# A change to a kernel

A Trainium2 kernel in raw Bass. Each change is traced through the code before it is run; then its result is given, and at the end why.

## The inputs

From the reference program:

~~~python
D_MODEL = 1024
BATCH = 1
SEQ = 512
DEPTH = 1
CHUNK = 64
Q_BLOCK = 2 * CHUNK
MIX_WIDTH = D_MODEL
POOL_WIDTH = MIX_WIDTH // 2
POOL_WINDOWS = (2, 4, 8, 16)
POOL_GROUP = POOL_WIDTH // len(POOL_WINDOWS)
ATTN_WIDTH = MIX_WIDTH - POOL_WIDTH
ATTN_HEADS = 8
HEAD_DIM = ATTN_WIDTH // ATTN_HEADS
IN_WIDTH = POOL_WIDTH + 3 * ATTN_WIDTH + ATTN_HEADS
PEER_HEADS = 8
PEER_KEYS = 128
PEER_EXPERTS = PEER_KEYS * PEER_KEYS
PEER_QUERY = 256
PEER_TOPK = 16
PEER_TOKEN_BLOCK = 128
EPS = 1e-6
kernel_name = "hybrid_pool_fox_peer_block"
_drawn_inputs = setup_inputs
def setup_inputs(seed: int = 0) -> dict:
    key = jax.random.key(seed)
    ks = jax.random.split(key, 16)
    f32 = jnp.float32
    nrm = lambda k, shape, s: jax.random.normal(k, shape, f32) * s
    return {
        "x": jax.random.normal(ks[0], (BATCH, SEQ, D_MODEL), f32),
        "norm1_g": 1.0 + nrm(ks[1], (DEPTH, D_MODEL), 0.02),
        "w_in": nrm(ks[2], (DEPTH, D_MODEL, IN_WIDTH), D_MODEL ** -0.5),
        "b_forget": jax.random.uniform(ks[3], (DEPTH, ATTN_HEADS), f32, 1.0, 4.0),
        "q_norm_g": 1.0 + nrm(ks[4], (DEPTH, ATTN_HEADS, HEAD_DIM), 0.02),
        "k_norm_g": 1.0 + nrm(ks[5], (DEPTH, ATTN_HEADS, HEAD_DIM), 0.02),
        "w_pool": nrm(ks[6], (DEPTH, len(POOL_WINDOWS), POOL_GROUP, POOL_GROUP), POOL_GROUP ** -0.5),
        "pool_scale": 1.0 + nrm(ks[7], (DEPTH, POOL_WIDTH), 0.02),
        "w_out": nrm(ks[8], (DEPTH, MIX_WIDTH, D_MODEL), MIX_WIDTH ** -0.5),
        "norm2_g": 1.0 + nrm(ks[9], (DEPTH, D_MODEL), 0.02),
        "w_query": nrm(ks[10], (DEPTH, D_MODEL, PEER_HEADS * PEER_QUERY), D_MODEL ** -0.5),
        "peer_sub_keys": nrm(ks[11], (DEPTH, 2, PEER_KEYS, PEER_QUERY // 2), (PEER_QUERY // 2) ** -0.5),
        "expert_u": nrm(ks[12], (DEPTH, PEER_EXPERTS, D_MODEL), D_MODEL ** -0.5),
        "expert_v": nrm(ks[13], (DEPTH, PEER_EXPERTS, D_MODEL), PEER_HEADS ** -0.5),
    }
def setup_inputs(seed=0):
    import zlib
    import numpy as np
    out = dict(_drawn_inputs(seed))
    spreads = {}
    factors = {'q_norm_g': 17.762, 'k_norm_g': 17.301, 'pool_scale': 8.341, 'norm2_g': 12.949}
    for name, (base, spread) in spreads.items():
        noise = np.random.default_rng([zlib.crc32(name.encode()), seed]).standard_normal(out[name].shape)
        drawn = base * np.exp(spread * noise) if base else spread * noise
        out[name] = __import__('jax').numpy.asarray(drawn.astype(out[name].dtype))
    for name, factor in factors.items():
        out[name] = (out[name] * factor).astype(out[name].dtype)
    return out
~~~

## The kernel

This version passes the check below. Parts that the changes do not touch are left out, as marked.

~~~python
import concourse.bass as bass
from concourse import mybir
from contextlib import ExitStack
F32 = mybir.dt.float32
F32R = mybir.dt.float32r
U32 = mybir.dt.uint32
BF16 = mybir.dt.bfloat16
ALU = mybir.AluOpType
ACT = mybir.ActivationFunctionType
AX = mybir.AxisListType
P = 128
T = 512
D = 1024
KD = D // P
TB = T // P
HEADS, DH = 8, 64
WINDOWS = (2, 4, 8, 16)
PH = 8
TOPK = 16
NKEY = 128
NCH = 128
PAD = 16
EPS = 1e-6
LOWEST = -3.0e38
VALUES = (0, 1, 2, 3)
F_W, F_LOW = 4, 32
QK_W = tuple(range(5, 13))
POOL_W, OUT_W, EARLY_W = 13, 17, 25
UP_EARLY = 4
NQ = 2 * PH
QUERY_W = EARLY_W + UP_EARLY
UP_W = QUERY_W + NQ
V_W = UP_W + NCH - UP_EARLY
END_W = V_W + NCH
RAW, SPLIT = 3, 4
FIRST = P
DT = T - FIRST
DB = DT // P
ROWS = 8
PICKS = PH * TOPK
FEW = 32
AT = DT - FEW
DOTS = FEW + PICKS
GROUP = 4
GROUPS = DT // GROUP
HALF = 64
HALVES = DT // HALF
KEPT = 2
SENT = HALVES - KEPT
HALF_GROUPS = HALF // GROUP
QUAD = 4
QUADS = NCH // QUAD
LOADS = 3
VRAW = 7
UNITS = ((3, 0), (0, 0), (3, 1), (0, 1), (1, 0), (1, 1), (2, 0), (2, 1))
DOTS_OF = {(3, 1): (2, 1, 2, 1), (0, 1): (2, 3, 2, 3), (1, 0): (2, 2, 2, 2), (1, 1): (2, 2, 2, 2),
           (2, 0): (2, 2, 3, 3), (2, 1): (3, 2, 3, 2)}
UPS_RETR, UPS_SOFT, UPS_GATE = 60, 6, 48
UP_SOFT = UP_EARLY + UPS_RETR
UP_GATE = UP_SOFT + UPS_SOFT
UP_REST = UP_GATE + UPS_GATE
CHUNK_GROUPS = GROUPS // UPS_GATE
TAIL_W = UP_W + UP_REST - UP_EARLY
UPS_FEW = 36
MOVE_QUERY, MOVE_UP, FEW_GELU = 11, 8, 40
ROWS_AT, ROWS_AGAIN = (-1, 4, 12), 41
DOTS_RETR = FEW + 20
DOTS_WAIT, DOTS_SOFT = 5, 11
DOTS_GATE = DOTS_RETR + DOTS_SOFT
GATE_DOTS, GATE_ROWS = 86, 86
DOTS_LATE = 6
SPLITS_ON_POOL = True
PIECES = 8
LINE = 512
LEFT_EDGE = 2176
C_ID, C_MASK, C_IOTA, C_BLOCK, C_ONES, C_CNT = 0, 128, 256, 384, 512, 640
N_CONST = 704
G1, G2, QG, KG, PS, BF = 0, 8, 16, 20, 24, 28
N_VEC = 128
def program(nc, xvT, wst, consts, w_pool, keysT, uT, u, v, out):
    g_dram = nc.dram_tensor("gates_dram", (SENT, P, NCH, HALF), F32, kind="Internal").ap()
    a_dram = nc.dram_tensor("a_dram", (NCH // 2, P, 2, AT), F32, kind="Internal").ap()
    f_dram = nc.dram_tensor("forget_dram", (HEADS, T), F32, kind="Internal").ap()
    v_rows = v.rearrange("c p n -> (c p) n")
    xT = xvT[:, N_VEC:].rearrange("p (k t) -> p k t", t=T)
    ctx = ExitStack()
    with ctx:
        def sb(name, shape, dt=F32, where=ctx, side=None):
            return where.enter_context(nc.sbuf_tensor(name, shape, dt, side=side))
        def sem(name):
            return ctx.enter_context(nc.semaphore(name))
        cst = sb("cst", [P, N_CONST])
        sb("to_line", [P, (-LEFT_EDGE // 4 - N_CONST) % (LINE // 4)])
        keys = sb("keys", [P, 2, NKEY])
        identr = sb("identr", [P, P], F32R)
        edge = ExitStack()
        edges = sb("edges", [P, 120], F32, edge, "right")
        rmin = edges[:, 0:2 * TB].rearrange("p (b o) -> p b o", o=2)
        rsum = edges[:, 2 * TB:4 * TB].rearrange("p (b o) -> p b o", o=2)
        dense = ExitStack()
        xv = sb("xv", [P, N_VEC + KD * T], F32, dense, "right")
        vec, x = xv[:, 0:N_VEC], xv[:, N_VEC:].rearrange("p (k t) -> p k t", t=T)
        hh = sb("hh", [P, KD, T], F32R, dense, "right")
        hl = sb("hl", [P, KD, T], F32R, dense, "right")
        dense.close()
        late = ExitStack()
        xraw = sb("xraw", [P, VRAW - RAW, D], F32, late, "right")
        gt = [sb(f"gt{i}", [P, SENT, QUAD * HALF], F32, late, "right") for i in (1, 2)]
        wf = [sb(f"wf{i}", [P, QUAD, AT], F32, late, "right") for i in (1, 2)]
        Wh = [sb("Wh1", [P, QUAD, DT], F32R, late, "right")]
        Wl = [sb("Wl1", [P, QUAD, DT], F32R, late, "right")]
        raw = sb("raw", [P, RAW, D])
        wh = sb("wh", [P, SPLIT, D], F32R)
# ... lines 114 to 145 left out
        few.close()
        picked = sb("picked", [P, ROWS, D], where=ups)
        picks = sb("picks", [P, PICKS], U32, ups)
        pick_a = sb("pick_a", [P, PICKS], where=ups)
# ... lines 150 to 154 left out
        gates.close()
        gt.insert(0, sb("gt0", [P, SENT, QUAD * HALF], where=ups))
        wf.insert(0, sb("wf0", [P, QUAD, AT], where=ups))
        Wh.insert(0, sb("Wh0", [P, QUAD, DT], F32R, ups))
        Wl.insert(0, sb("Wl0", [P, QUAD, DT], F32R, ups))
        ups.close()
        retr = ExitStack()
        sc = sb("sc", [P, NQ, TB, NKEY], where=retr)
        qh = sb("qh", [P, 2, T], where=retr)
        sc2 = sb("sc2", [P, 4, NKEY], where=retr)
        kv = sb("kv", [P, 8, TOPK], where=retr)
        ku = sb("ku", [P, 8, TOPK], U32, where=retr)
        cand = sb("cand", [P, 4, TOPK, TOPK], where=retr)
        cand2 = sb("cand2", [P, 4, TOPK * TOPK], where=retr)
        pos = sb("pos", [P, 4, TOPK], U32, where=retr)
        ab = sb("ab", [P, 2, 4, TOPK], U32, where=retr)
        hit = sb("hit", [P, 2, 4, TOPK, TOPK], where=retr)
        best = sb("best", [P, TB, PH, TOPK], where=retr)
        ge = sb("ge", [P, TB, PH, TOPK], where=retr)
        gs = sb("gs", [P, TB, PH], where=retr)
        gr = sb("gr", [P, TB, PH], where=retr)
        listed = sb("listed", [P, PICKS], U32, retr)
        moved = sb("moved", [P, FEW], U32, retr)
        few_a = sb("few_a", [P, 2, FEW], where=retr)
        retr.close()
        y = gbuf[:, 0, :, :].rearrange("p c t -> p (c t)")
        low = [ctx.enter_context(nc.psum_tensor(f"bank{i}", [P, T], F32)) for i in range(6)]
        wide = ctx.enter_context(nc.psum_tensor("wide", [P, 2 * T], F32))
        bank = low + [wide[:, 0:T], wide[:, T:2 * T]]
        H_BANKS = (0, 3)
        GP = 2
        SS, PV = 2, 3
        S_BANK, PT_BANK = 4, 6
        GATE_BANK, IOTA_BANK = 4, 5
        LIST_BANK = 2
# ... lines 190 to 232 left out
        picks_ready, rows_t_ready = sem("picks_ready"), sem("rows_t_ready")
        row_in = [sem(f"row_in{i}") for i in range(ROWS)]
        dots_done, pick_gelu, pick_ready = sem("dots_done"), sem("pick_gelu"), sem("pick_ready")
        first_init, first_added = sem("first_init"), sem("first_added")
        x_free = sem("x_free")
        gt_in = [sem(f"gt_in{i}") for i in range(LOADS)]
        at_in = [sem(f"at_in{i}") for i in range(LOADS)]
        wf_ready, W_hi, W_lo = sem("wf_ready"), sem("W_hi"), sem("W_lo")
        v_lo = sem("v_lo")
# ... lines 242 to 244 left out
        FREE_BANKS = 2
        BLOCKS = {1: (0, 1), 2: (2,), 3: (3,)}
        PIECES_OF = {1: ((0, 0), (0, 1), (1, 1)), 2: ((0, 2), (1, 2), (2, 2)), 3: ((0, 3), (1, 3), (2, 3), (3, 3))}
# ... lines 248 to 262 left out
        def sums(i):
            return [(5, "ss", i), (6, "norm", i)]
        stages = [("norm1", 0, [])] + [("proj", n, []) for n in VALUES]
        stages += [("proj", F_W, []), ("columns", 0, []), ("proj", QK_W[0], []), ("proj", QK_W[1], sums(0))]
        stages += [("proj", QK_W[2], sums(1)), ("proj", QK_W[3], [(3, "parts", 2)])]
        stages += pair(0, QK_W[4]) + pair(1, QK_W[6]) + pair(2, POOL_W) + pair(3, POOL_W + 2)
        stages += [("begin", OUT_W, []), ("turn", (3, 3), []), ("mean", 3, [])]
        stages += [("begin", OUT_W + 1, []), ("poolmix", 2, []), ("pv", 3, [])]
        stages += [("proj", OUT_W, [(7, "poolmix", 3)])] + [("proj", OUT_W + m, []) for m in range(1, KD)]
        stages += [("norm2", 0, []), ("early", 0, [])]
        in_turn = [s for what, i, inner in stages for s in [(w, j) for _, w, j in inner] + [(what, i)]]
        def kind(n):
            return ("f" if n == F_W else "v" if n in VALUES else "qk" if n in QK_W else "pool" if n < OUT_W
                    else "out")
        def z_of(n):
            return QK_W.index(n) if n in QK_W else n - POOL_W + len(QK_W)
        def bank_of(n):
            return n % 2
        def taken(n):
            return {"f": (f_taken, 1), "out": (x1_ready, n - OUT_W + 1)}.get(kind(n)) or (zc_ready, z_of(n) + 1)
        BEGUN, LEFT = (4, 5, 6), (0, 1, 7, 2, 3)
        SQ_QK, SQ_OUT = KD, 2 * KD
        POOL_HI = tuple(range(QK_W[4] + 3, OUT_W + 3)) if SPLITS_ON_POOL else ()
        def made_hi(n):
            return n + 1 - sum(m <= n for m in POOL_HI)
        def block_of(c, b, o):
            return 2 * TB * c + 2 * b + o
        def turned(c, r, o):
            return 6 * c + 2 * (r - 1) + o + 1
        def saved(c, r, o):
            return 8 * c + (2 * (o + 1) if r == 1 else 2 * r + o + 1)
        def a_of(j):
            return act_a[:, (j // 2) % 2, j % 2, :]
        def done_up(j):
            return j - UP_EARLY + NQ + 1
        def by_dve(n):
            return (n - V_W) % QUAD == QUAD - 1 if n >= V_W else n >= TAIL_W and (n - TAIL_W) % 2 == 1
        def low_done(n):
            return v_lo if by_dve(n) else w_lo, sum(by_dve(m) == by_dve(n) for m in range(n + 1))
        def raw_of(n):
            s = (n - V_W) % VRAW
            return raw[:, n % RAW, :] if n < V_W else raw[:, (V_W + s) % RAW, :] if s < RAW else xraw[:, s - RAW, :]
        def landed(n):
            c = n - V_W
            return (raw_in[n % RAW], 16 * (n // RAW + 1)) if n < V_W else (v_in[c % VRAW], 16 * (c // VRAW + 1))
        def rows_after(n):
            c, gate, rest = n - UP_W, UP_GATE - UP_EARLY, UP_REST - UP_EARLY
            first = FEW + ROWS + gate - ROWS_AGAIN
            tail = DOTS - first - GATE_ROWS
            def beside(j):
                if j < ROWS:
                    return ROWS_AT[0] + j // 2
                if j < FEW // 2:
                    return ROWS_AT[1] + j - ROWS
                if j < FEW + ROWS:
                    return ROWS_AT[2] + j - FEW // 2
                return ROWS_AGAIN + j - FEW - ROWS
            retr = [j for j in range(first) if c == beside(j)]
            gates = [first + i for i in range(GATE_ROWS) if c == gate + i * UPS_GATE // GATE_ROWS]
            last = [first + GATE_ROWS + i for i in range(tail) if c == rest + i * (NCH - UP_REST - 1) // tail]
            downs = [DOTS + i for i in range(PICKS) if n == (V_W + i - 2 if i >= ROWS else V_W - 2 + i // 2)]
            return retr + gates + last + downs
        def row_in_x(k):
            return (in_x[k // 2] if k else in_row), 16
        def few_gates(q):
            return gbuf[:, KEPT - 1, QUAD * q:QUAD * q + QUAD, HALF - FEW:HALF]
        block = ctx.enter_context(nc.Block())
        @block.sync
        def _(sp):
            def load_x(i):
                sp.dma_start(x[:, 2 * i:2 * i + 2, :], xT[:, 2 * i:2 * i + 2, :]).then_inc(in_x[i], 16)
            def load_first():
                sp.dma_start(raw[:, 0, 0:T], wst[0][:, 0:T]).then_inc(in_half, 16)
                sp.dma_start(xv[:, 0:N_VEC + T], xvT[:, 0:N_VEC + T]).then_inc(in_row, 16)
                sp.dma_start(raw[:, 0, T:], wst[0][:, T:]).then_inc(raw_in[0], 16)
                sp.dma_start(x[:, 1, :], xT[:, 1, :]).then_inc(in_x[0], 16)
                load_x(1)
            def load_quad(q):
                s, chunks = q % LOADS, slice(QUAD * q, QUAD * q + QUAD)
                if q == 0:
                    sp.wait_ge(oh_used, GROUPS)
                    for half in range(2):
                        sp.wait_ge(gp_stored[half], 16 * PIECES * (SENT // 2))
                elif q < LOADS:
                    sp.wait_ge(w_used, V_W)
                else:
                    sp.wait_ge(W_lo, 2 * (q - LOADS + 1))
                sp.dma_start(gt[s][:, :, :], g_dram[:, :, chunks, :].rearrange("h p c t -> p h (c t)"))\
                  .then_inc(gt_in[s], 16)
                for j in range(2):
                    sp.wait_ge(a_out[j], 16 * (q + 1))
                sp.dma_start(wf[s][:, :, :].rearrange("p (g c) t -> p g (c t)", g=2),
                             a_dram[2 * q:2 * q + 2].rearrange("g p c t -> p g (c t)")).then_inc(at_in[s], 16)
            def weights(n):
                if n < EARLY_W:
                    return wst[n]
                if n < QUERY_W:
                    return uT[n - EARLY_W]
                if n < UP_W:
                    return wst[EARLY_W + n - QUERY_W]
                return uT[UP_EARLY + n - UP_W] if n < V_W else v[n - V_W]
            load_first()
            for n in range(1, END_W):
                if n == 4:
                    sp.dma_start(wp[:, :, :], w_pool).then_inc(in_pool, 16)
                    sp.dma_start(keys[:, :, :], keysT).then_inc(in_keys, 16)
                c = n - V_W
                for q in range(QUADS):
                    if c == (-4, 3, 5)[q] if q < LOADS else c == QUAD * q - 6:
                        load_quad(q)
                if RAW <= c < VRAW:
                    sp.wait_ge(x_free, 1)
                elif c >= VRAW:
                    sp.wait_ge(*low_done(n - VRAW))
                elif n >= RAW:
                    sp.wait_ge(*low_done(n - RAW))
                sp.dma_start(raw_of(n), weights(n)).then_inc(landed(n)[0], 16)
                if n in (1, 2):
                    load_x(n + 1)
                if n == 2:
                    sp.dma_start(cst[:, :], consts).then_inc(in_consts, 16)
            sp.wait_ge(dve_copied, 1)
            sp.dma_start(out[0], y[:, 0:D]).then_inc(stored, 16)
            for b in range(DB - 1):
                sp.wait_ge(dve_copied, b + 2)
                sp.wait_ge(act_copied, b + 1)
                sp.dma_start(out[1 + b], y[:, (1 + b) * D:(2 + b) * D]).then_inc(stored, 16)
            sp.wait_ge(dve_copied, DB + 1)
            sp.dma_start(out[DB][:, 0:T], y[:, DB * D:DB * D + T]).then_inc(stored, 16)
            sp.wait_ge(act_copied, DB)
            sp.dma_start(out[DB][:, T:D], y[:, DB * D + T:(DB + 1) * D]).then_inc(stored, 16)
            sp.wait_ge(stored, 16 * (TB + 1))
        @block.gpsimd
        def _(pool):
            for n in range(END_W):
                if n == 0:
                    pool.wait_ge(half_hi, 1)
                    pool.tensor_tensor(wl[:, 0, 0:T], raw[:, 0, 0:T], wh[:, 0, 0:T].bitcast(F32), ALU.subtract)\
                        .then_inc(half_lo, 1)
                    pool.wait_ge(half_lo, 1)
                    pool.wait_ge(early_lo, 1)
                    pool.sem_inc(w_lo, 1)
                elif n == 1:
                    pool.wait_ge(early_lo, 3)
                    pool.sem_inc(w_lo, 1)
                elif n == F_W:
                    of_raw, of_hi, of_lo = (a[:, s, :].rearrange("p (k m) -> p k m", k=KD)
                                            for a, s in ((raw, n % RAW), (wh, n % SPLIT), (wl, n % SPLIT)))
                    heads = slice(F_LOW, F_LOW + HEADS)
                    pool.wait_ge(w_hi, made_hi(n))
                    pool.tensor_copy(of_lo[:, :, 0:HEADS], of_hi[:, :, heads].bitcast(F32)).then_inc(f_split, 1)
                    pool.wait_ge(f_split, 1)
                    pool.tensor_tensor(of_lo[:, :, heads], of_raw[:, :, heads], of_hi[:, :, heads].bitcast(F32),
                                       ALU.subtract).then_inc(w_lo, 1)
                elif not by_dve(n):
# ... lines 418 to 431 left out
                for j in rows_after(n):
                    if j in (0, FEW // 2):
                        pool.wait_ge(moved_in, 16 * (P // FEW) * (1 if j == 0 else 2))
                        pool.wait_ge(rows_t_ready, 1)
                    elif j == FEW:
                        pool.wait_ge(picks_ready, 1)
                    if j >= DOTS + ROWS:
                        pool.wait_ge(first_added, j - DOTS - ROWS + 1)
                    elif j >= ROWS:
                        pool.wait_ge(dots_done, j - ROWS + 1)
                    at = moved[:, j:j + 1] if j < FEW else picks[:, (j - FEW) % PICKS:(j - FEW) % PICKS + 1]
                    pool.indirect_dma_start(out=picked[:, j % ROWS, :], out_offset=None, in_=u if j < DOTS else v_rows,
                                            in_offset=bass.IndirectOffsetOnAxis(ap=at, axis=0))\
                        .then_inc(row_in[j % ROWS], 16)
        @block.scalar
        def _(act):
            split = 0
            def hi_to(last):
                nonlocal split
                while split <= min(last, END_W - 1):
                    n, split = split, split + 1
                    if n in POOL_HI:
                        continue
                    act.wait_ge(*landed(n))
                    if n >= SPLIT:
                        act.wait_ge(w_used, n - SPLIT + 1)
                    part = slice(T, D) if n < 2 else slice(0, D)
                    act.activation(wh[:, n % SPLIT, part], raw_of(n)[:, part], ACT.Copy).then_inc(w_hi, 1)
            def square(i, src):
                if i >= 3:
                    act.wait_ge(sq_used, i - 2)
                act.activation(sq[:, i % 3, :], src, ACT.Square).then_inc(sq_ready, 1)
            def forget(h):
                act.dma_start(nf[:, h % 2, :], f_dram[h:h + 1, :].broadcast_to([P, T])).then_inc(nf_in[h % 2], 16)
            act.preload_act_table_set("natural_log_exp_and_others")
            roots = 0
            for what, i in in_turn:
                if what == "norm1":
# ... lines 470 to 475 left out
                    for k in range(KD):
# ... lines 477 to 479 left out
                        if k == 2:
                            act.wait_ge(*landed(1))
                            act.activation(wh[:, 1, 0:T], raw[:, 1, 0:T], ACT.Copy).then_inc(half_hi, 1)
                            hi_to(1)
                        square(k, x[:, k, :])
                        if k in (0, 3, 5):
                            hi_to((k + 1) // 2)
                elif what == "proj":
                    n = i
                    if n >= 2 and kind(n) != "qk":
                        hi_to(n + 3)
                    if kind(n) == "f":
                        act.wait_ge(w_used, F_W + 1)
# ... lines 493 to 501 left out
                    elif kind(n) in ("qk", "pool"):
# ... lines 503 to 511 left out
                        if kind(n) == "qk":
                            hi_to(n + 3)
                        if n == QK_W[0]:
                            act.wait_ge(f_done, 1)
# ... lines 516 to 566 left out
                if what == "norm1":
                    hi_to(SPLIT)
                if what in ("norm1", "ss", "norm2"):
                    act.wait_ge(var_ready, roots + 1)
# ... lines 571 to 576 left out
                if what == "norm1":
                    hi_to(SPLIT + 1)
                if what == "norm2":
                    for k in range(KD):
# ... lines 581 to 583 left out
                        if k in (0, 3, 6):
                            hi_to(EARLY_W + 3 + k // 3)
                        act.activation(hh[:, k, :], bank[H_BANKS[k % 2]][:, :], ACT.Copy).then_inc(h_hi, 1)
                if what == "early":
                    for j in range(UP_EARLY):
                        act.wait_ge(early_scaled, j + 1)
                        act.activation(a_of(j), bank[S_BANK + j][:, 0:AT], ACT.Gelu).then_inc(early_done, 1)
                        hi_to(EARLY_W + j + SPLIT)
                        if j % 2:
                            act.wait_ge(early_done, j + 1)
# ... lines 594 to 598 left out
            for whole, part in ((hh, few_h), (hl, few_l)):
                act.activation(part.rearrange("p k (q t) -> p k q t", t=FEW),
                               whole[:, :, T - FEW:T].bitcast(F32).unsqueeze(2).broadcast_to([P, KD, P // FEW, FEW]),
                               ACT.Copy).then_inc(few_copied, 1)
            def save_scores(k):
                act.wait_ge(sc_prod, k + 1)
                act.activation(sc[:, k, :, :].rearrange("p b k -> p (b k)"), bank[S_BANK + k % 2][:, :], ACT.Copy)\
                   .then_inc(sc_saved, 1)
            def move_list(half):
                act.wait_ge(listed_ready, half + 1)
                size = FEW // 2
                for q in range(P // FEW):
                    first = PICKS // 2 * half + size * q
                    act.dma_start(moved[FEW * q:FEW * (q + 1), size * half:size * (half + 1)],
                                  listed[P - FEW:P, first:first + size]).then_inc(moved_in, 16)
            for k in range(NQ):
                n = QUERY_W + k
                if k == MOVE_QUERY:
                    move_list(0)
                act.wait_ge(w_used, n + 1)
                if k >= 2:
                    act.wait_ge(sc_prod, k - 1)
                act.activation(qh[:, k % 2, :], bank[n % 2][:, :], ACT.Copy).then_inc(out_done, 1)
                hi_to(n + SPLIT)
                if k:
                    save_scores(k - 1)
            save_scores(NQ - 1)
            def up(j):
                n = UP_W + j - UP_EARLY
                if j % 2 == 0:
                    act.wait_ge(a_out[(j // 2) % 2], 16 * (j // 4))
                act.wait_ge(w_used, n + 1)
                act.activation(a_of(j), bank[n % 2][:, 0:AT], ACT.Gelu).then_inc(out_done, 1)
                hi_to(n + SPLIT)
                if j % 2:
                    act.wait_ge(out_done, done_up(j))
                    act.dma_start(a_dram[j // 2], act_a[:, (j // 2) % 2, :, :]).then_inc(a_out[(j // 2) % 2], 16)
            for j in range(UP_EARLY, UP_SOFT):
                if j == UP_EARLY + MOVE_UP:
                    move_list(1)
                if j == UP_EARLY + FEW_GELU:
                    act.wait_ge(dots_done, FEW)
                    act.activation(few_a[:, 0, :], few_a[:, 0, :], ACT.Gelu).then_inc(few_gelu, 1)
                up(j)
            act.wait_ge(gd_ready, 1)
            act.activation(ge[:, :, :, :], best[:, :, :, :], ACT.Exp).then_inc(ge_ready, 1)
            for j in range(UP_SOFT, UP_GATE - 1):
                up(j)
            for a in range(2):
                act.wait_ge(tr_ready, a + 1)
                act.activation(slotT[:, a, 0:DT], bank[S_BANK + a][:, 0:DT], ACT.Copy).then_inc(tr_saved, 1)
            act.wait_ge(tr_saved, 2)
            act.activation(bank[IOTA_BANK][:, 0:P], iota, ACT.Copy).then_inc(tr_saved, 1)
            up(UP_GATE - 1)
            act.wait_ge(few_scaled, 1)
            act.activation(slotT[:, 2, 0:DT], bank[GATE_BANK][:, 0:DT], ACT.Copy).then_inc(tr_saved, 1)
            act.wait_ge(tr_saved, 4)
            for j in range(UP_GATE, UP_REST):
                odd = CHUNK_GROUPS * (j - UP_GATE) + 1
                act.wait_ge(oh_equal, odd // 2 + 1)
                for t in range(GROUP):
                    act.activation(oh[:, odd % 2, 0, t, :], oh[:, odd % 2, 0, t, :], ACT.Copy,
                                   scale=slotT[:, 2, GROUP * odd + t:GROUP * odd + t + 1]).then_inc(oh_scaled, 1)
                for g in range(CHUNK_GROUPS * (j - UP_GATE), CHUNK_GROUPS * (j - UP_GATE + 1)):
                    half, at = g // HALF_GROUPS, GROUP * (g % HALF_GROUPS)
                    if at == 0 and half >= 2:
                        act.wait_ge(gp_stored[half % 2], 16 * PIECES * (half // 2))
                    act.wait_ge(oh_used, g + 1)
                    act.activation(gbuf[:, half % 2, :, at:at + GROUP],
                                   bank[GP + g % 2][:, :].rearrange("j (t i) -> j i t", t=GROUP), ACT.Copy)\
                       .then_inc(gp_used, 1)
                up(j)
                full, piece = divmod(CHUNK_GROUPS * (j - UP_GATE + 1) // (HALF_GROUPS // PIECES), PIECES)
                if 1 <= full <= SENT:
                    half, rows = full - 1, slice(piece * NCH // PIECES, (piece + 1) * NCH // PIECES)
                    if piece == 0:
                        act.wait_ge(gp_used, FREE_BANKS + HALF_GROUPS * full)
                    act.dma_start(g_dram[half, :, rows, :], gbuf[:, half % 2, rows, :])\
                       .then_inc(gp_stored[half % 2], 16)
            def weights_hi(q):
                if q >= 2:
                    act.wait_ge(w_used, V_W + QUAD * (q - 1))
                act.activation(Wh[q % 2][:, :, AT:DT], few_gates(q), ACT.Copy).then_inc(W_hi, 1)
                act.wait_ge(wf_ready, 3 * (q + 1))
                act.activation(Wh[q % 2][:, :, 0:AT], wf[q % LOADS][:, :, :], ACT.Copy).then_inc(W_hi, 1)
            for j in range(UP_REST, NCH):
                if j == NCH - 1:
                    weights_hi(0)
                up(j)
            for q in range(1, QUADS):
                hi_to(V_W + QUAD * q)
                weights_hi(q)
                if q == 1:
                    act.wait_ge(dots_done, DOTS)
                    act.activation(pick_a[:, :], pick_a[:, :], ACT.Gelu).then_inc(pick_gelu, 1)
            hi_to(END_W - 1)
            for b in range(DB):
                act.wait_ge(y_done, 2 * b + 2)
                act.activation(y[:, (1 + b) * D + T:(2 + b) * D], bank[2 * b + 1][:, :], ACT.Copy).then_inc(act_copied, 1)
        @block.tensor
        def _(pe):
            def three(dst, ah, al, bh, bl, start, stop):
                pe.matmul(dst, ah, bh, start=start, stop=False)
                pe.matmul(dst, ah, bl, start=False, stop=False)
                return pe.matmul(dst, al, bh, start=False, stop=stop)
            def project(dst, s, right_h, right_l, between=None, order=range(KD), at=slice(0, T), first=0, last=KD - 1):
                for k in order:
                    if between is not None:
                        between(k)
                    done = three(dst, wh[:, s, k * P:(k + 1) * P], wl[:, s, k * P:(k + 1) * P],
                                 right_h[:, k, at], right_l[:, k, at], k == first, k == last)
                if order[-1] == last:
                    done.then_inc(w_used, 1)
            def sum_square(i):
                if i < 2:
                    pe.wait_ge(sq_ready, SQ_QK + i + 1)
                    done = pe.matmul(bank[SS][:, :], block_ones, sq[:, (SQ_QK + i) % 3, :], start=True, stop=True)
                else:
                    pe.wait_ge(blockr_ready, 1)
                    pe.wait_ge(sq_lo, i - 1)
                    pe.matmul(bank[SS][:, :], blockr[:, :], sq_high[:, :], start=True, stop=False)
                    done = pe.matmul(bank[SS][:, :], blockr[:, :], sq_low[:, :], start=False, stop=True)
                done.then_inc(sq_used, 1)
            def sum_all(used):
                pe.wait_ge(sq_used, used)
                pe.matmul(bank[SS][:, :], ones, newt[:, :], start=True, stop=True).then_inc(ss_done, 1)
            pe.wait_ge(zeroed, 1)
            for columns in (T, T, T // 2):
                pe.matmul(bank[PV][:, 0:columns], pm[:, 0:P], pm[:, 0:columns], start=True, stop=True)
            last_in_bank = {}
            def free_bank(n):
                if bank_of(n) in last_in_bank:
                    pe.wait_ge(*taken(last_in_bank[bank_of(n)]))
                last_in_bank[bank_of(n)] = n
            def run(what, i, inner):
                if what == "norm1":
                    for n in VALUES[:3]:
                        run("proj", n, [])
                    pe.wait_ge(in_consts, 16)
                    sum_all(KD)
# ... lines 739 to 743 left out
                elif what == "proj":
# ... lines 745 to 774 left out
                    def between(k):
                        if n == OUT_W and k < 4:
                            pe.wait_ge(pool_lo, k + 1)
                        elif n == OUT_W:
                            pe.wait_ge(att_lo, k - 3)
                        for at, w, j in inner:
                            if at == k:
                                run(w, j, [])
# ... lines 783 to 792 left out
                    project(bank[bank_of(n)][:, :], n % SPLIT, *((hh, hl) if kd == "out" else (mh, ml)), between,
                            LEFT if begun else range(KD), first=BEGUN[0] if begun else 0,
                            last=LEFT[-1] if begun else KD - 1)
                elif what == "begin":
                    pe.wait_ge(w_lo, i + 1)
                    free_bank(i)
                    project(bank[bank_of(i)][:, :], i % SPLIT, hh, hl,
                            lambda k: pe.wait_ge(att_lo, k - 3), BEGUN, first=BEGUN[0])
                elif what == "ss":
                    pe.wait_ge(col_ready, 2)
# ... lines 803 to 851 left out
                    def first_early(k):
                        if k == KD - 3:
                            sum_all(3 * KD)
                        pe.wait_ge(g_lo, KD + k + 1)
# ... lines 856 to 864 left out
            def rows_to_wide(high, low_, tokens):
                for kk in range(KD):
                    at = slice(kk * P, (kk + 1) * P)
                    pe.matmul(wide[:, at], high[:, kk, tokens], identr[:, :], start=(kk % 4 == 0), stop=False)
                    last = pe.matmul(wide[:, at], low_[:, kk, tokens], identr[:, :], start=False, stop=(kk % 4 == 3))
                last.then_inc(rows_t_ready, 1)
            def scores(k):
                pe.wait_ge(out_done, k + 1)
                pe.wait_ge(early_done, UP_EARLY)
                if k >= 2:
                    pe.wait_ge(sc_saved, k - 1)
                for b in range(TB):
                    last = pe.matmul(bank[S_BANK + k % 2][:, b * P:(b + 1) * P], qh[:, k % 2, b * P:(b + 1) * P],
                                     keys[:, k % 2, :], start=True, stop=True)
                last.then_inc(sc_prod, 1)
# ... lines 880 to 892 left out
            def up(n, static, between=None, low=None):
                if low is None:
                    pe.wait_ge(w_lo, n + 1)
                else:
                    pe.wait_ge(*low)
                pe.wait_ge(out_done, n - (QUERY_W + 1))
                project(bank[static % 2][:, 0:AT], static % SPLIT, hh, hl, between, at=slice(FIRST, FIRST + AT))
            def ups_of(first, count):
                static = UP_W + first - UP_EARLY
                with pe.Fori(0, count // SPLIT) as it:
                    for i in range(SPLIT):
                        up(it * SPLIT + (static + i), static + i)
                for n in range(static + count - count % SPLIT, static + count):
                    up(n, n)
            def turn(a):
                for b in range(DB):
                    last = pe.transpose(bank[S_BANK + a % 2][:, b * P:(b + 1) * P],
                                        sel[:, a, 1 + b, :, :].rearrange("p h k -> p (h k)"), ident)
                last.then_inc(tr_ready, 1)
            def turn_gates(k):
                if k == KD - 1:
                    pe.wait_ge(tr_saved, 1)
                    turn(2)
            ups_of(UP_EARLY, UPS_FEW)
            pe.wait_ge(dots_done, FEW)
            rows_to_wide(hh, hl, slice(0, FIRST))
            ups_of(UP_EARLY + UPS_FEW, UPS_RETR + UPS_SOFT - 1 - UPS_FEW)
            pe.wait_ge(sel_ready, 1)
            pe.wait_ge(sc_saved, NQ)
# ... lines 922 to 924 left out
            up(last_soft, last_soft, turn_gates)
            with pe.Fori(0, UPS_GATE // SPLIT) as it:
                for i in range(SPLIT):
                    def frames(k):
# ... lines 929 to 942 left out
                    up(it * SPLIT + static, static, frames)
            for n in range(TAIL_W, V_W):
                up(n, n, low=low_done(n))
            def residual(b, done):
                for half in range(2):
                    for kk in range(4):
                        last = pe.matmul(bank[done + half][:, kk * P:(kk + 1) * P], x[:, 4 * half + kk, b * P:(b + 1) * P],
                                         ident, start=(kk == 0), stop=(b == 0 and kk == 3), is_transpose=True)
                return last
# ... lines 952 to 960 left out
            def quad(q, s, last):
                pe.wait_ge(W_lo, 2 * (q + 1))
                for c in range(QUAD):
                    static = V_W + QUAD * s + c
                    if c == QUAD - 1:
                        pe.wait_ge(v_lo, q + low_done(V_W + c)[1])
                    else:
                        pe.wait_ge(w_lo, q * (QUAD - 1) + low_done(V_W + c)[1])
                    end = last and c == QUAD - 1
                    for b in range(DB):
                        for half in range(2):
# ... lines 972 to 976 left out
                    if not end:
                        done.then_inc(w_used, 1)
            with pe.Fori(0, QUADS // 2 - 1) as it:
                for s in range(2):
                    quad(it * 2 + s, s, False)
            for s in range(2):
                quad(QUADS - 2 + s, s, s == 1)
        @block.vector
        def _(dve):
            count = 0
            def lo_part(i, k, hi_done, lo_done, high, low, whole):
                dve.wait_ge(hi_done, i + 1)
                dve.tensor_tensor(low[:, k, :], whole, high[:, k, :].bitcast(F32), ALU.subtract)\
                   .then_inc(lo_done, 1)
            def step(instruction):
                nonlocal count
                count += 1
                instruction.then_inc(dve_done, 1)
            def fence():
                dve.wait_ge(dve_done, count)
# ... lines 997 to 1003 left out
            def add_square(k, i):
                if k:
                    dve.wait_ge(sq_ready, i + 1)
                if k == 1:
                    dve.tensor_tensor(bank[SS][:, :], sq[:, (i - 1) % 3, :], sq[:, i % 3, :], ALU.add).then_inc(sq_used, 2)
                elif k:
                    dve.wait_ge(sq_used, i)
                    dve.tensor_tensor(newt[:, :] if k == KD - 1 else bank[SS][:, :], bank[SS][:, :], sq[:, i % 3, :],
                                      ALU.add).then_inc(sq_used, 1)
            def times_gain(i, g, high, low):
                k = i % KD
                if i % KD >= 2:
                    dve.wait_ge(g_lo, i - 1)
                dve.tensor_scalar(zc[:, k % 2, :], x[:, k, :], vec[:, g + k:g + k + 1], None, ALU.mult)\
                   .then_inc(g_ready, 1)
                add_square(k, k if i < KD else SQ_OUT + k)
                lo_part(i, k, g_hi, g_lo, high, low, zc[:, k % 2, :])
            def low_weights(n, part):
                dve.tensor_tensor(wl[:, n, part], raw[:, n, part], wh[:, n, part].bitcast(F32), ALU.subtract)\
                   .then_inc(early_lo, 1)
            for what, i in in_turn:
# ... lines 1025 to 1134 left out
                elif what == "mean":
                    g, z = i, len(QK_W) + i
                    w = WINDOWS[g]
                    dve.wait_ge(zc_ready, z + 1)
# ... lines 1139 to 1186 left out
                elif what == "scale":
                    c, r = i
                    first, end = BLOCKS[r][0], BLOCKS[r][-1] + 1
                    dve.wait_ge(e_ready, block_of(c, end - 1, 1) + 1)
                    step(dve.reciprocal(rrec[:, first:end, :], rsum[:, first:end, :]))
                    fence()
                    for b in BLOCKS[r]:
# ... lines 1194 to 1201 left out
            def dot(j):
                if j in (0, FEW):
                    dve.wait_ge(rows_t_ready, 1 + j // FEW)
                dve.wait_ge(row_in[j % ROWS], 16 * (j // ROWS + 1))
                if j:
                    dve.wait_ge(dots_done, j)
                dve.scalar_tensor_tensor(picked[:, j % ROWS, :], picked[:, j % ROWS, :], 1.0, wide[:, :], ALU.mult, ALU.mult,
                                         accum_out=few_a[:, 0, j:j + 1] if j < FEW else pick_a[:, j - FEW:j - FEW + 1])\
                   .then_inc(dots_done, 1)
            taken_dots = 0
            def dots_to(n):
                nonlocal taken_dots
                while taken_dots < n:
                    dot(taken_dots)
                    taken_dots += 1
# ... lines 1217 to 1279 left out
            def list_picks(b, heads, of):
                fence()
                return dve.scalar_tensor_tensor(of.rearrange("p (h k) -> p h k", k=TOPK), sel[:, 0, b, heads, :],
                                                float(NKEY), sel[:, 1, b, heads, :], ALU.mult, ALU.add)
# ... lines 1284 to 1337 left out
            def add_row(i):
                j = DOTS + i
                dve.wait_ge(row_in[j % ROWS], 16 * (j // ROWS + 1))
                if i:
                    dve.wait_ge(first_added, i)
                else:
                    dve.wait_ge(pick_gelu, 1)
                    dve.tensor_tensor(pick_a[:, :], pick_a[:, :], pick_gate[:, :], ALU.mult).then_inc(pick_ready, 1)
                    dve.wait_ge(pick_ready, 1)
                    dve.wait_ge(first_init, 1)
                dve.scalar_tensor_tensor(wide[:, :], picked[:, j % ROWS, :], pick_a[:, i:i + 1], wide[:, :],
                                         ALU.mult, ALU.add).then_inc(first_added, 1)
            def split_lo(n):
                dve.wait_ge(w_hi, made_hi(n))
                dve.tensor_tensor(wl[:, n % SPLIT, :], raw_of(n), wh[:, n % SPLIT, :].bitcast(F32), ALU.subtract)\
                   .then_inc(v_lo, 1)
            def sent_product(q):
                s = q % LOADS
                of = wf[s][:, :, 0:SENT * HALF].rearrange("p c (h t) -> p c h t", t=HALF)
                dve.wait_ge(gt_in[s], 16 * (q // LOADS + 1))
                dve.wait_ge(at_in[s], 16 * (q // LOADS + 1))
                dve.tensor_tensor(of, gt[s][:, :, :].rearrange("p h (c t) -> p c h t", c=QUAD), of, ALU.mult)\
                   .then_inc(wf_ready, 1)
            def kept_product(q):
                chunks = slice(QUAD * q, QUAD * q + QUAD)
                for half in range(KEPT):
                    first = (SENT + half) * HALF
                    size = min(HALF, AT - first)
                    of = wf[q % LOADS][:, :, first:first + size]
                    dve.tensor_tensor(of, gbuf[:, half, chunks, 0:size], of, ALU.mult).then_inc(wf_ready, 1)
            def weights_lo(q):
                dve.wait_ge(W_hi, 2 * (q + 1))
                dve.tensor_tensor(Wl[q % 2][:, :, AT:DT], few_gates(q), Wh[q % 2][:, :, AT:DT].bitcast(F32), ALU.subtract)\
                   .then_inc(W_lo, 1)
                dve.wait_ge(wf_ready, 3 * (q + 1))
                dve.tensor_tensor(Wl[q % 2][:, :, 0:AT], wf[q % LOADS][:, :, :], Wh[q % 2][:, :, 0:AT].bitcast(F32),
                                  ALU.subtract).then_inc(W_lo, 1)
            late_splits = [n for n in range(TAIL_W, V_W) if by_dve(n)]
            left = DOTS - DOTS_LATE - taken_dots
            for i, n in enumerate(late_splits):
                split_lo(n)
                dots_to(DOTS - DOTS_LATE - left + (i + 1) * left // len(late_splits))
            dve.wait_ge(gp_used, FREE_BANKS + GROUPS)
            sent_product(0)
            kept_product(0)
            dots_to(DOTS)
            weights_lo(0)
            sent_product(1)
            kept_product(1)
            for q in range(1, QUADS + 1):
                first = QUAD * (q - 1)
                split_lo(V_W + first + QUAD - 1)
                add_row(first)
                if q + 1 < QUADS:
                    sent_product(q + 1)
                add_row(first + 1)
                if q < QUADS:
                    weights_lo(q)
                add_row(first + 2)
                if q + 1 < QUADS:
                    kept_product(q + 1)
                add_row(first + 3)
            dve.wait_ge(first_added, PICKS)
            dve.tensor_copy(y[:, 0:D], wide[:, :]).then_inc(dve_copied, 1)
            for b in range(DB):
                dve.wait_ge(y_done, 2 * b + 1)
                dve.tensor_copy(y[:, (1 + b) * D:(1 + b) * D + T], bank[2 * b][:, :]).then_inc(dve_copied, 1)
_OUT = "out_dram"
def _constants(np):
    c = np.zeros((P, N_CONST), np.float32)
    p = np.arange(P)
    c[:, C_ID:C_ID + P] = np.eye(P)
    c[:, C_MASK:C_MASK + P] = np.where(p[None, :] <= p[:, None], 0.0, 1.0e30)
    c[:, C_IOTA:C_IOTA + P] = p[None, :]
    c[:, C_BLOCK:C_BLOCK + P] = p[:, None] // DH == p[None, :] // DH
    c[:, C_ONES:C_ONES + P] = 1.0
    for g, w in enumerate(WINDOWS):
        c[:, C_CNT + PAD * g:C_CNT + PAD * (g + 1)] = 1.0 / np.minimum(np.arange(PAD) + 1, w)
    return c
def kernel(x, norm1_g, w_in, b_forget, q_norm_g, k_norm_g, w_pool, pool_scale, w_out,
           norm2_g, w_query, peer_sub_keys, expert_u, expert_v):
    import numpy as np
    import concourse.bacc as bacc
    from concourse.bass_utils import run_bass_kernel_spmd
    a = {n: np.asarray(v) for n, v in dict(x=x, n1=norm1_g, wi=w_in, bf=b_forget, qg=q_norm_g, kg=k_norm_g,
                                           wp=w_pool, ps=pool_scale, wo=w_out, n2=norm2_g, wq=w_query,
                                           sk=peer_sub_keys, u=expert_u, v=expert_v).items()}
    def column_chunks(w):
        n = w.shape[1] // P
        return w.reshape(KD, P, n, P).transpose(2, 1, 0, 3).reshape(n, P, KD * P)
    wi = a["wi"][0]
    forget = np.pad(wi[:, 4 * T:], ((0, 0), (F_LOW, P - F_LOW - HEADS)))
    cols = column_chunks(wi[:, :4 * T])
    values = wi[:, 3 * T:4 * T].reshape(4, 2, P, T).transpose(0, 2, 1, 3).reshape(4, P, 2 * T)
    qk = [cols[o + c] for c in range(4) for o in (4, 8)]
    wst = np.concatenate([values, column_chunks(forget), qk, cols[0:4], column_chunks(a["wo"][0]),
                          column_chunks(a["wq"][0])])
    per_channel = [a["n1"][0].reshape(8, P).T, a["n2"][0].reshape(8, P).T, a["qg"][0].reshape(4, P).T,
                   a["kg"][0].reshape(4, P).T, a["ps"][0].reshape(4, P).T,
                   np.pad(a["bf"][0], (0, P - HEADS))[:, None]]
    vecs = np.pad(np.concatenate(per_channel, axis=1), ((0, 0), (0, N_VEC - BF - 1)))
    ins = {
        "xvT": np.concatenate([vecs, a["x"][0].T.reshape(KD, P, T).transpose(1, 0, 2).reshape(P, KD * T)], axis=1),
# ... lines 1441 to 1451 left out
    aps = [nc.dram_tensor(n, v.shape, mybir.dt.from_np(v.dtype), kind="ExternalInput").ap() for n, v in ins.items()]
    aps.append(nc.dram_tensor(_OUT, (TB, P, D), F32, kind="ExternalOutput").ap())
# ... lines 1454 to 1457 left out
~~~

## The check

Each version is built for the chip and then run in the instruction-level simulator with its race detector on. The run must end, and the outputs must be finite and agree with the reference within bounds. A version can fail by a data race, a semaphore race, a deadlock, NaN or inf, wrong values, a read of memory that it has not written, or a refusal by the build. The simulator fills memory that was never written with NaN and refuses most reads of bytes that still belong to an earlier tile.

## Change 1, to the kernel above

~~~diff
--- before.py
+++ after.py
@@ -55,15 +55,17 @@
 UNITS = ((3, 0), (0, 0), (3, 1), (0, 1), (1, 0), (1, 1), (2, 0), (2, 1))
 DOTS_OF = {(3, 1): (2, 1, 2, 1), (0, 1): (2, 3, 2, 3), (1, 0): (2, 2, 2, 2), (1, 1): (2, 2, 2, 2),
            (2, 0): (2, 2, 3, 3), (2, 1): (3, 2, 3, 2)}
-UPS_RETR, UPS_SOFT, UPS_GATE = 60, 6, 48
+UPS_RETR, UPS_SOFT, UPS_GATE = 65, 6, 48
 UP_SOFT = UP_EARLY + UPS_RETR
 UP_GATE = UP_SOFT + UPS_SOFT
 UP_REST = UP_GATE + UPS_GATE
 CHUNK_GROUPS = GROUPS // UPS_GATE
 TAIL_W = UP_W + UP_REST - UP_EARLY
-UPS_FEW = 36
-MOVE_QUERY, MOVE_UP, FEW_GELU = 11, 8, 40
-ROWS_AT, ROWS_AGAIN = (-1, 4, 12), 41
+UPS_FEW = 44
+MOVE_QUERY, MOVE_UP, FEW_GELU = 14, 11, 47
+ROWS_AT = (0, 0, 1, 1, 2, 2, 3, 3, 6, 7, 8, 11, 12, 14, 15, 16, 17, 18, 19, 21, 22, 24, 25, 26, 27, 28, 29, 30, 32, 33,
+           35, 36, 37, 38, 39, 40, 42, 43, 45, 46, 48, 49, 50, 51, 53, 54, 55, 56, 57, 58, 59, 60, 61, 62, 63, 64, 65, 66,
+           67, 68, 69, 69, 70, 70)
 DOTS_RETR = FEW + 20
 DOTS_WAIT, DOTS_SOFT = 5, 11
 DOTS_GATE = DOTS_RETR + DOTS_SOFT
@@ -307,17 +309,9 @@
             return (raw_in[n % RAW], 16 * (n // RAW + 1)) if n < V_W else (v_in[c % VRAW], 16 * (c // VRAW + 1))
         def rows_after(n):
             c, gate, rest = n - UP_W, UP_GATE - UP_EARLY, UP_REST - UP_EARLY
-            first = FEW + ROWS + gate - ROWS_AGAIN
+            first = len(ROWS_AT)
             tail = DOTS - first - GATE_ROWS
-            def beside(j):
-                if j < ROWS:
-                    return ROWS_AT[0] + j // 2
-                if j < FEW // 2:
-                    return ROWS_AT[1] + j - ROWS
-                if j < FEW + ROWS:
-                    return ROWS_AT[2] + j - FEW // 2
-                return ROWS_AGAIN + j - FEW - ROWS
-            retr = [j for j in range(first) if c == beside(j)]
+            retr = [j for j in range(first) if c == ROWS_AT[j]]
             gates = [first + i for i in range(GATE_ROWS) if c == gate + i * UPS_GATE // GATE_ROWS]
             last = [first + GATE_ROWS + i for i in range(tail) if c == rest + i * (NCH - UP_REST - 1) // tail]
             downs = [DOTS + i for i in range(PICKS) if n == (V_W + i - 2 if i >= ROWS else V_W - 2 + i // 2)]
@@ -368,7 +362,7 @@
                     sp.dma_start(keys[:, :, :], keysT).then_inc(in_keys, 16)
                 c = n - V_W
                 for q in range(QUADS):
-                    if c == (-4, 3, 5)[q] if q < LOADS else c == QUAD * q - 6:
+                    if c == (0, 3, 5)[q] if q < LOADS else c == QUAD * q - 6:
                         load_quad(q)
                 if RAW <= c < VRAW:
                     sp.wait_ge(x_free, 1)
@@ -686,9 +680,10 @@
                     weights_hi(0)
                 up(j)
             for q in range(1, QUADS):
-                hi_to(V_W + QUAD * q)
+                hi_to(V_W + QUAD * q - (q == 1))
                 weights_hi(q)
                 if q == 1:
+                    hi_to(V_W + QUAD)
                     act.wait_ge(dots_done, DOTS)
                     act.activation(pick_a[:, :], pick_a[:, :], ACT.Gelu).then_inc(pick_gelu, 1)
             hi_to(END_W - 1)
@@ -1387,11 +1382,13 @@
             for q in range(1, QUADS + 1):
                 first = QUAD * (q - 1)
                 split_lo(V_W + first + QUAD - 1)
+                if q == 1:
+                    weights_lo(q)
                 add_row(first)
                 if q + 1 < QUADS:
                     sent_product(q + 1)
                 add_row(first + 1)
-                if q < QUADS:
+                if 1 < q < QUADS:
                     weights_lo(q)
                 add_row(first + 2)
                 if q + 1 < QUADS:
~~~

### Trace

1. Hunks in order.
- Constants: `UPS_RETR` 65 moves `UP_SOFT` to 69, `UP_GATE` to 75, `UP_REST` to 123, `TAIL_W` to 164. `UP_W` = 45 and `V_W` = 169 stay. `UPS_FEW`, `MOVE_QUERY`, `MOVE_UP`, `FEW_GELU` move; `ROWS_AT` becomes a table.
- `rows_after`: `first`, `tail`, `retr`; touches `picked`, `row_in`, `dots_done`, `moved_in`, `picks_ready`.
- SP: `load_quad(0)` moves from c = -4 to c = 0; `gt[0]`, `wf[0]`, `gt_in`, `at_in`.
- ScalarE: for q = 1, `hi_to(173)` moves behind `weights_hi(1)`; `Wh[1]`, `W_hi`, `w_hi`.
- VectorE: `weights_lo(1)` moves ahead of `add_row(0)`; `Wl[1]`, `W_lo`.

2. Is every row gathered once and in order? `ROWS_AT` has 30 + 28 + 6 = 64 non-decreasing entries ending at 70. `gates` gives j = 64..149 at c = 71..118. `tail` = 160 - 64 - 86 = 10, and `last` gives c = 119 + 4i//10 = 119, 119, 119, 120, 120, 121, 121, 121, 122, 122 for j = 150..159. At n = 167 (c = 122) the list is 158, 159, then downs 160, 161. The order is intact, so slot `j % ROWS` stays guarded by `pool.wait_ge(dots_done, j - ROWS + 1)`.

3. TensorE counts. `ups_of(4, 44)` runs 11 trips, n = 45..88. `ups_of(48, 26)` runs 6 trips plus 2, n = 89..114; n = 115 is the last soft one, the gate loop has 48 (116..163), the tail is 164..168. Slot and bank use `static`, which differs from n by a multiple of 4. `last_soft` and the gate `static` are set in lines left out. ScalarE's `up(j)` pairs by `j % 2` whatever the phase, so an odd `UP_GATE` changes no `a_out` count.

4. Can the second list's increments meet the first `moved_in` wait? Pool waits for 64 at j = 0 (c = 0) and for 128 at j = 16 (c = 17). `move_list(1)` is issued before `up(15)`. ScalarE has by then waited on `w_used` for c = 10, TensorE waited on `w_lo` for c = 10, and Pool made that split after passing its wait at c = 0. The Trainium skill, "DMA: Bandwidth & Descriptors", warns that DMAs in flight on one semaphore can fill each other's count; here both waits are for the full total issued, through that chain. `move_list(0)` at k = 14 is only later than before.

5. Does the retrieval phase lock? Pool at c needs `hi_to` from ScalarE's up four chunks earlier.
- To reach `move_list(1)`, Pool must pass c = 9; j = 10 (c = 8) needs 3 dots, whose rows went out at c ≤ 1.
- TensorE stops at `pe.wait_ge(dots_done, FEW)` after c = 43. Row 31 goes out at c = 36 and needs 24 dots. Pool splits c = 43 after j = 36 (c = 42), needing 29 dots.
- Row 40 (c = 48) needs 33 dots, hence `rows_t_ready` 2, given after c = 43.
- The `few_gelu` step comes before `up(51)`; ScalarE needs c = 46 used, so Pool past j = 38, 31 dots.
- ScalarE stops at `gd_ready` after c = 64 with highs made to c = 68, which allows rows to j = 59; `DOTS_RETR` + `DOTS_WAIT` is 57.
- TensorE stops at `sel_ready` after c = 69; `up(73)` makes highs to c = 73; dot 62 (`DOTS_GATE` = 63) needs the row at c = 70.
VectorE's placement of these dots is left out. Against the printed constants every row is reachable.

6. Gate phase. Rows start one index lower than before (64, was 65). At gate chunk c', Pool issues about j = 65 + 1.8c' and needs about 58 + 1.8c' dots, while VectorE starts from 63. Dot 148 needs the row at c = 71 + 84·48//86 = 117, inside the loop. There is slack in both directions; `frames` is left out.

7. Tail. `by_dve` holds for 165 and 167; Pool splits 164, 166, 168. VectorE runs `split_lo(165)`, dots, `split_lo(167)`, dots to 154. SP loads 167 after `low_done(164)` and 168 after `low_done(165)`. Pool at n = 167 needs 151, 152, 153, 154 dots. The last equals `DOTS - DOTS_LATE`, reached before `sent_product(0)`, so Pool gets to split 168 without the quad load. Rows 162, 163 come after that split and need 155, 156. `split_lo(165)` overwrites `wl` slot 1; its `w_hi` wait implies ScalarE's `w_used` ≥ 162, so n = 161 has been read.

8. Does the later `load_quad(0)` block a weight? It precedes the DMA for n = 169. It waits on `oh_used` ≥ 96, `gp_stored` ≥ 256 and `a_out` ≥ 16, all given by the end of the gate loop. ScalarE first needs `landed(169)` in `up(124)`, after that loop. `weights_hi(0)` before `up(127)` waits on `wf_ready` 3, which needs this load and `gp_used`, neither tied to n = 168. `up(126)` needs `landed(171)`, hence `low_done(168)`, given in step 7. The waits inside `load_quad` are unchanged, so `gt[0]` and `wf[0]` keep their guards.

9. Is `Wh[1]` written too early? For q = 1 `weights_hi` has no wait before its first write, and the `w_used` ≥ 170 wait of `hi_to(173)` no longer precedes it. In the `late` stack `Wh1` begins after 16384 + 8192 + 11264 = 35840 bytes and `Wl1` ends at 48128; `hl` spans 33280 to 49664 in `dense`, so both overlay `hl`. The last printed reader of `hl` is TensorE's up for n = 168. `up(127)` does `act.wait_ge(w_used, n + 1)` = 169 before `weights_hi(1)`. Its `hi_to(172)` also waits on `landed(172)`, which SP issued after `sp.wait_ge(x_free, 1)`. The overlay is ordered.

10. Can the moved `weights_lo(1)` stall or race? It waits on `W_hi` ≥ 4. ScalarE gives that after `wf_ready` ≥ 6, which `sent_product(1)` and `kept_product(1)` give earlier on VectorE; `load_quad(1)` needs only `w_used` ≥ 169 and `a_out` ≥ 32. `split_lo(172)` needs the high made in `up(127)`. Then `hi_to(173)` needs `w_used` 170: `W_lo` 2 and Pool's split of 169, after rows needing 156 dots. The Gelu on `pick_a` follows, and `add_row(0)` proceeds. `W_lo` still rises by two per q in order of q, and `1 < q < QUADS` prevents a second call. The write of `Wl[1]` is behind the `W_hi` wait and so behind `w_used` 169; the read of `wf[1]` is behind `wf_ready` 6.

11. Weighing. No buffer, shape or operand changes, and the arithmetic is the same; mainly pacing moves. No printed wait forms a cycle, the tightest point being 154 dots needed against 154 given in step 7. The riskiest new access is the earlier write of `Wh[1]` over `hl`, closed by `act.wait_ge(w_used, n + 1)` in `up(127)`. What remains open is VectorE's dot pacing in the lines left out. The version is expected to pass.

Verdict before the run: it passes the check (chance of passing: 88 in 100).

### Result

The version passed the check.

## Why change 1 passed

A near version deadlocked:

~~~text
DeadlockException: Deadlock detected!
simulate(): machine quiescent with 7 timeline(s) still parked — deadlock:
  Core 0: SP waits for PE, PE waits for ACT, ACT waits for SP.
  The program has branches, so an instruction said to be still to come may never run.
  Core 0: SP is stuck at I-392 (EventSemaphore, just before kernel.py:344): oh_used (Sem183) is 95 and must be >= 96. PE I-6951 (Matmult, kernel.py:934) adds 1 on each pass of its loop, and PE is stuck in that loop at I-7120; 7 more instructions would add to it.
[cut]
~~~

From that version to this one:

~~~diff
--- before.py
+++ after.py
@@ -363,5 +363,5 @@
                 c = n - V_W
                 for q in range(QUADS):
-                    if c == (-3, 3, 5)[q] if q < LOADS else c == QUAD * q - 6:
+                    if c == (0, 3, 5)[q] if q < LOADS else c == QUAD * q - 6:
                         load_quad(q)
                 if RAW <= c < VRAW:
~~~

The tightest place is where SP runs `load_quad(0)`. Its `sp.wait_ge(oh_used, GROUPS)` holds back every weight load behind it until all 96 groups are done. The rule comes from the code: no weight that ScalarE needs before its last gate step may be issued behind that wait.

`UPS_RETR` = 65 moves the gate loop to n = 116..163. ScalarE's `up(121)` (n = 162) calls `hi_to(n + SPLIT)` and waits for `landed(166)`. Only after that, at j = 122, does it scale group 95 (`oh_scaled`).

The near version had -3, which puts the wait before the load of n = 166. SP waited for 96, ScalarE waited for weight 166, and TensorE lacked group 95. This matches the message: `oh_used` at 95, SP waits for PE, PE for ACT, ACT for SP. The wait at I-7120 is likely on `oh_scaled`; `frames` is left out.

With `(0, 3, 5)[q]` the wait stands before n = 169, first needed in `up(124)`, after the loop. The earlier kernel's -4 (n = 165) held because its loop ended at n = 158, where `hi_to` reached only 162. Keeping -4 here would likely lock as well (not run). The pass is the simulator's only.

On a chip. No chip run of this version is shown, and a pass in the simulator leaves that open.

The trace in hindsight. Step 8 decided it: it placed `load_quad(0)` before n = 169 and found ScalarE's first need of `landed(169)` in `up(124)`, after the gate loop. 

Step 3 rested on left-out lines for `last_soft` and the gate `static`, step 4 on Pool's left-out split, steps 5 and 6 on VectorE's left-out dot placement and `frames`. Step 9 assumed unpadded stacking on the right side for its offsets, though its ordering holds through `w_used` 169 either way.

The pass settles, for the simulator, the open doubt on VectorE's dot pacing and the 154-dot margin of step 7.

To carry over. When phase lengths shift in a kernel whose single load queue holds a wait for a phase's end, recompute the furthest weight that the look-ahead (`hi_to(n + SPLIT)`) needs before that phase's last step, and check that its load is issued ahead of the wait.
